# A change to a kernel

A Trainium2 kernel in raw Bass. Each change is traced through the code before it is run; then its result is given, and at the end why.

## The inputs

From the reference program:

~~~python
D_MODEL = 1024
BATCH = 1
SEQ = 256
DEPTH = 1
DEC_BATCH = 8
DEC_SEQ = 8
PAST_LEN = 2048
PAGE_SIZE = 128
MIX_WIDTH = D_MODEL
MOBA_HEADS = 8
MOBA_HEAD_DIM = 64
D_MOBA = MOBA_HEADS * MOBA_HEAD_DIM
MOBA_BLOCK = 256
MOBA_TOPK = 3
Q_BLOCK = 32
ROPE_THETA = 500000.0
ROPE_DIMS = MOBA_HEAD_DIM // 4
GLA_HEADS = 4
GLA_DK = 64
GLA_DV = 128
D_GLA_K = GLA_HEADS * GLA_DK
D_GLA = GLA_HEADS * GLA_DV
GLA_GATE_RANK = 16
GLA_GATE_NORM = 16.0
GLA_CHUNK = 64
D_FF = 2816
N_SUBLAYERS = 3
ALPHA = (2.0 * DEPTH) ** 0.25
BETA = (8.0 * DEPTH) ** -0.25
LN_EPS = 1e-5
RMS_EPS = 1e-6
MIX_COLS = (D_MOBA, D_MOBA, D_MOBA, D_GLA_K, D_GLA_K, D_GLA, D_GLA, GLA_GATE_RANK)
MIX_SPLITS = tuple(int(s) for s in np.cumsum(MIX_COLS)[:-1])
D_MIX_IN = int(sum(MIX_COLS))
kernel_name = 'hybrid_moba_gla_macaron_step'
_drawn_inputs = setup_inputs
def setup_inputs(seed: int = 0) -> dict:
    key = jax.random.key(seed)
    ks = jax.random.split(key, 21)
    n_pages = PAST_LEN // PAGE_SIZE
    n_phys = (DEC_BATCH * n_pages * 5) // 4
    def nrm(k, shape, scale):
        return jax.random.normal(k, shape, jnp.float32) * scale
    page_table = jax.random.permutation(ks[5], n_phys)[:DEC_BATCH * n_pages]
    page_table = page_table.reshape(DEC_BATCH, n_pages).astype(jnp.int32)
    return {
        'x_prompt': nrm(ks[0], (BATCH, SEQ, D_MODEL), 1.0),
        'x_sample': nrm(ks[1], (DEC_BATCH, DEC_SEQ, D_MODEL), 1.0),
        'cache_k': nrm(ks[2], (DEPTH, n_phys, PAGE_SIZE, MOBA_HEADS, MOBA_HEAD_DIM), 1.0),
        'cache_v': nrm(ks[3], (DEPTH, n_phys, PAGE_SIZE, MOBA_HEADS, MOBA_HEAD_DIM), 1.0),
        'state_gla': nrm(ks[4], (DEPTH, DEC_BATCH, GLA_HEADS, GLA_DK, GLA_DV), 1.0),
        'page_table': page_table,
        'c_prompt': nrm(ks[6], (BATCH, D_MODEL), 1.0),
        'c_sample': nrm(ks[7], (DEC_BATCH, D_MODEL), 1.0),
        'w_ada': nrm(ks[8], (DEPTH, D_MODEL, 3 * N_SUBLAYERS * D_MODEL), 0.5 * D_MODEL ** -0.5),
        'b_ada': nrm(ks[9], (DEPTH, 3 * N_SUBLAYERS * D_MODEL), 0.01),
        'ln_g': 1.0 + nrm(ks[10], (DEPTH, N_SUBLAYERS, D_MODEL), 0.01),
        'ln_b': nrm(ks[11], (DEPTH, N_SUBLAYERS, D_MODEL), 0.01),
        'w_ffn1_in': nrm(ks[12], (DEPTH, D_MODEL, 2 * D_FF), D_MODEL ** -0.5),
        'w_ffn1_out': nrm(ks[13], (DEPTH, D_FF, D_MODEL), BETA * D_FF ** -0.5),
        'w_mix_in': nrm(ks[14], (DEPTH, D_MODEL, D_MIX_IN), D_MODEL ** -0.5),
        'w_gk_up': nrm(ks[15], (DEPTH, GLA_GATE_RANK, D_GLA_K), GLA_GATE_RANK ** -0.5),
        'b_gk': nrm(ks[16], (DEPTH, D_GLA_K), 0.1),
        'gla_norm_g': 1.0 + nrm(ks[17], (DEPTH, GLA_DV), 0.01),
        'w_mix_out': nrm(ks[18], (DEPTH, MIX_WIDTH, D_MODEL), BETA * MIX_WIDTH ** -0.5),
        'w_ffn2_in': nrm(ks[19], (DEPTH, D_MODEL, 2 * D_FF), D_MODEL ** -0.5),
        'w_ffn2_out': nrm(ks[20], (DEPTH, D_FF, D_MODEL), BETA * D_FF ** -0.5),
    }
def setup_inputs(seed=0):
    import zlib
    import numpy as np
    out = dict(_drawn_inputs(seed))
    spreads = {}
    factors = {'ln_g': 3.106, 'gla_norm_g': 200.0, 'cache_v': 15.89, 'ln_b': 5.512, 'cache_k': 4.979}
    for name, (base, spread) in spreads.items():
        noise = np.random.default_rng([zlib.crc32(name.encode()), seed]).standard_normal(out[name].shape)
        drawn = base * np.exp(spread * noise) if base else spread * noise
        out[name] = __import__('jax').numpy.asarray(drawn.astype(out[name].dtype))
    for name, factor in factors.items():
        out[name] = (out[name] * factor).astype(out[name].dtype)
    return out
~~~

## The kernel

This version passes the check below. Parts that the changes do not touch are left out, as marked.

~~~python
from contextlib import ExitStack
import numpy as np
import concourse.bass as bass
from concourse import mybir
F32 = mybir.dt.float32
F32R = mybir.dt.float32r
I32 = mybir.dt.int32
ALU = mybir.AluOpType
ACT = mybir.ActivationFunctionType
X_AXIS = mybir.AxisListType.X
P = 128
D = 1024
KT = D // P
S = 256
NB, T = 8, 8
NS = NB * T
N = S + NS
# ... lines 18 to 20 left out
H, HD = 8, 64
HP = H // 2
# ... lines 23 to 44 left out
NCH = 24
SLOT = 2048
R = 4
A1, F1, O1, A2, MI, MO, F2, O2, END = 0, 8, 52, 68, 74, 86, 90, 112, 128
# ... lines 49 to 52 left out
READ = {"F1": 1, "O1": 23, "MI": 31, "MO": 43, "F2": 47, "O2": 69}
# ... lines 54 to 62 left out
def is_ada(n):
    return n < F1 or (F1 <= n < O1 and (n - F1) % 2 == 1) or A2 <= n < MI
# ... lines 65 to 101 left out
        fills += [("kd", 0), ("kd", 1)]
    if k == 15:
        fills += [("sp",)]
    return fills
def key_fills(i, j):
    return [("k", i, j, bi, p) for bi in range(2) for p in range(4)]
# ... lines 108 to 116 stand in the diff
GAPS[8] += [("nv", t) for t in range(3)]
GAPS[10] += [("nvg", t) for t in range(3)]
FILLS = [key for gap in GAPS for key in gap]
IN_MI = len(FILLS)
AT_POINT = {x: x - 4 for x in range(4, 11)} | {x: x + 1 for x in range(11, 19)}
def point_fills(x):
# ... lines 123 to 150 left out
FILL_AT = {key: n for n, key in enumerate(FILLS)}
# ... lines 152 to 155 left out
def place_groups():
    queue, last, buf, before = [(RING_AT[MI] + x) % R for x in range(R)] + [IN_C, IN_H, IN_P], {}, [], []
# ... lines 158 to 170 left out
BANK[FILL_AT[("pick", NPAIR - 1)]] = 7
# ... lines 172 to 187 left out
def dve_through(n):
    return n + 1 - act_through(n)
def v_index(i, bi, g):
    return 8 * i + 4 * bi + g
def shape_constants():
    p = np.arange(P)
    parts = {}
    parts["ident"] = np.eye(P)
# ... lines 196 to 209 stand in the diff
    ang = (pos[None, :] * inv.astype(np.float32)[:, None]).astype(np.float32)
# ... lines 211 to 217 stand in the diff
    parts["reset"] = reset
    q = p[:, None]
    c1 = np.where(np.arange(P)[None] <= q, 0.0, NEG)
    c2 = np.where(np.arange(S)[None] <= q + P, 0.0, NEG)
    parts["causal"] = np.concatenate([c1, c2], 1)
    c_, bi_, hh_, t_ = p // 32, p // 16 % 2, p // 8 % 2, p % 8
    own = np.full((P, NPAIR, NS), NEG)
# ... lines 225 to 228 left out
    parts["own"] = own.reshape(P, -1)
    f = np.arange(4 * HD)[None]
    parts["diag"] = ((f // P == bi_[:, None]) & (f // HD % 2 == hh_[:, None])).astype(float)
    f = np.arange(HP * 2 * T)[None]
    parts["sel"] = ((f // 16 == c_[:, None]) & (f // 8 % 2 == bi_[:, None]) & (f % 8 == t_[:, None])).astype(float)
    tie = (np.arange(NBLK)[None, :] < np.arange(NBLK)[:, None]).astype(float)
    parts["tie"] = np.broadcast_to(tie.reshape(1, -1), (P, NBLK * NBLK))
    j, i = p[:, None], p[None, :]
    masks = [(j // 8 == i // 8) & (j <= i)]
    for hf in (8, 16, 32, 64):
        masks.append((j // (2 * hf) == i // (2 * hf)) & (j // hf % 2 == 0) & (i // hf % 2 == 1))
    parts["gmask"] = np.stack(masks, 1).reshape(P, -1).astype(float)
    parts["bmask"] = (np.arange(NB)[None] == q // T).astype(float)
    at, out = {}, []
    w = 0
    for name, a in parts.items():
        at[name] = (w, w + a.shape[1])
        w += a.shape[1]
        out.append(a)
    return at, np.ascontiguousarray(np.concatenate(out, 1).astype(np.float32))
CAT, CTAB = shape_constants()
# ... lines 250 to 257 left out
def layer_kernel(nc, a, o):
    ctx = ExitStack()
    with ctx:
        def sb(name, shape, dt=F32, where=ctx):
            return where.enter_context(nc.sbuf_tensor(name, shape, dt))
        def sem(name):
            return ctx.enter_context(nc.semaphore(name))
        cst = sb("cst", [P, CTAB.shape[1]])
        def C(name, rows=P):
            lo, hi = CAT[name]
            return cst[0:rows, lo:hi]
# ... lines 269 to 273 left out
        kT = sb("kT", [P, 2, HP, 512])
# ... lines 275 to 295 left out
        zsum = sb("zsum", [P, N])
        rstd = sb("rstd", [P, N])
        eb_kept = sb("eb_kept", [P, 2 * NS])
        sg = sb("sg", [P, 2, N])
        hf = sb("hf", [P, 2, N])
# ... lines 301 to 306 left out
        Qz = sb("Qz", [P, NB, HP, 32])
        knew = sb("knew", [P, HP, NS])
        vnew = sb("vnew", [P, H * HD])
# ... lines 310 to 323 left out
        with ExitStack() as mixer:
            M = sb("M", [P, NCH, N], F32, mixer)
# ... lines 326 to 341 left out
        def raw_view(n):
            if n == MO:
                return M[:, :, :].rearrange("p c n -> p (c n)")[:, 0:SLOT]
            if A2 <= n < A2 + 2:
                return (in_hh, in_hl)[n - A2][:, :]
            return W[:, 0:SLOT] if n == MO + 1 else raw[:, RING_AT[n] % R, :]
        def landing(n):
# ... lines 349 to 355 stand in the diff
        def page_at(b, j):
            if b == IN_H:
                half = (pages_h, pages_l)[j // 2][:, HP:KT, :].rearrange("p c n -> p (c n)")
                return half[:, 512 * (j % 2):512 * (j % 2) + 512]
            if b == IN_M:
                return M[:, :, :].rearrange("p c n -> p (c n)")[:, 512 * j:512 * j + 512]
            if b == IN_W:
                return W[:, 512 * j:512 * j + 512]
            if b == IN_C:
                half = (used_up, M[:, CVG:CVG + 4, :].rearrange("p c n -> p (c n)"))[j // 2]
                return half[:, 512 * (j % 2):512 * (j % 2) + 512]
# ... lines 367 to 372 stand in the diff
            return B[BANK[FILL_AT[key]]][:, :]
        taken = [0]
        def cut(w):
            taken[0] += w
            assert taken[0] <= WORK
            return W[:, taken[0] - w:taken[0]]
# ... lines 379 to 389 left out
        att01 = M[:, CV:CV + 4, :].rearrange("p c n -> p (c n)")[:, 0:512].rearrange("p (h i) -> p h i", h=GH)
# ... lines 391 to 393 left out
        gtmp = M[:, CQG:CQG + 4, :].rearrange("p c n -> p (c n)")
        gsq = [sg[:, 0, :], hf[:, 0, :], sg[:, 1, :], hf[:, 1, :]]
        prob_own, PT_own, om = arow[:, 0, 0:P], arow[:, 0, P:2 * P], arow[:, 1, :]
        qgT, kgT, ggT = M[:, CQG:CQG + 2, :], M[:, CKG:CKG + 2, :], M[:, CGG:CGG + 4, :]
# ... lines 398 to 402 left out
        own_mask = C("own").rearrange("p (i s) -> p i s", i=NPAIR)
        tie_mask = C("tie").rearrange("p (n m) -> p n m", n=NBLK)
        gmask = C("gmask").rearrange("p (l i) -> p l i", l=5)
# ... lines 406 to 414 left out
        act_step, dve_step, pool_step = sem("act_step"), sem("dve_step"), sem("pool_step")
        c_sig, c_silu, c_T, c_ready, c_zero = sem("c_sig"), sem("c_silu"), sem("c_T"), sem("c_ready"), sem("c_zero")
        prm_T, x_T, x_copied = sem("prm_T"), sem("x_T"), sem("x_copied")
        out_read = sem("out_read")
        ada_row, ada_comb, ada_sum = sem("ada_row"), sem("ada_comb"), sem("ada_sum")
        hs_ready, h_ready, hh_ready, hl_ready = sem("hs_ready"), sem("h_ready"), sem("hh_ready"), sem("hl_ready")
        hs_scaled, hs_mult = sem("hs_scaled"), sem("hs_mult")
        sig_ready, g_ready = sem("sig_ready"), sem("g_ready")
        z_ready, zsum_ready = sem("z_ready"), sem("zsum_ready")
# ... lines 424 to 429 stand in the diff
        g_abs, g_ln, g_D, g_e, g_qk = sem("g_abs"), sem("g_ln"), sem("g_D"), sem("g_e"), sem("g_qk")
        g_eb, kd_diff, g_kd, kd_ready, att_ready = (sem("g_eb"), sem("kd_diff"), sem("g_kd"), sem("kd_ready"),
                                                    sem("att_ready"))
        go_sq, go_r, go_o, go_hi, go_done = sem("go_sq"), sem("go_r"), sem("go_o"), sem("go_hi"), sem("go_done")
        rows_zero, s_rows = sem("rows_zero"), sem("affine_rows_landed")
        z_turned, moments, y_root, y_rstd = sem("z_turned"), sem("moments"), sem("y_root"), sem("y_rstd")
# ... lines 436 to 438 left out
        tp_filled, tp_act, tp_dve = sem("tp_filled"), sem("tp_act"), sem("tp_dve")
# ... lines 440 to 469 left out
        def _(sp):
# ... lines 471 to 475 left out
            def wait_used(n):
                kind, i, g, bi = PAGE_GROUPS[n]
                if kind == "k":
                    sp.wait_ge(tp_filled, FILL_AT[("k", i, g, bi, 3)] + 1)
                else:
                    sp.wait_ge(v_used, v_index(i, bi, g) + 1)
            def wait_free(t):
# ... lines 483 to 485 left out
                elif n == MO:
                    wait_used(LAST_GROUP[IN_M])
                elif n == MO + 1:
                    wait_used(LAST_GROUP[IN_W])
                elif MO + 2 <= n < F2 + 2:
                    wait_used(LAST_GROUP[RING_AT[n] % R])
                elif n >= R:
# ... lines 493 to 531 left out
            def load_pages(n):
# ... lines 533 to 541 left out
                elif b == IN_H or b == IN_P:
                    sp.wait_ge(used, MI + 12)
                elif b == IN_C:
                    sp.wait_ge(roped, 8)
                    sp.wait_ge(tp_filled, FILL_AT[("nvg", 2)] + 1)
                elif b == IN_M:
                    sp.wait_ge(tp_filled, FILL_AT[("ps", 7)] + 1)
                elif b == IN_W:
                    sp.wait_ge(stored, 4 * 16)
                    sp.wait_ge(tp_filled, FILL_AT[("go", 3)] + 1)
                else:
                    sp.wait_ge(lo_ready, split_through(MI + 8 + (b - RING_AT[MI]) % R))
# ... lines 554 to 567 left out
            for i in range(11):
# ... lines 569 to 572 left out
                if i == 1:
                    sp.dma_start(cst[:, EARLY:], a["ctab"][:, EARLY:]).then_inc(s_cst, 16)
# ... lines 575 to 620 left out
        def _(pe):
# ... lines 622 to 667 left out
            def early_slot(k):
                t = At(MO + k)
                vh, vl = split_view(wh, t.n0, "wide"), split_view(wl, t.n0, "wide")
                parts = [(c, 0, N) for c in range(HP, KT)] + [(c, 0, S) for c in range(HP)]
# ... lines 672 to 726 left out
            def hidden_out(base, read, hidden_before, between):
                pe.wait_ge(g_ready, hidden_before + 11)
                for i in range(4):
                    for j in range(4):
                        if j % 2 == 0:
                            pe.wait_ge(out_read, i * 2 + (read + j // 2 - 1))
# ... lines 733 to 739 left out
            def norm_mean(s):
# ... lines 741 to 747 left out
                pe.matmul(MEAN, C("mean"), Z[:, KT - 1, :], start=False, stop=True).then_inc(mean_ready, 1)
# ... lines 749 to 795 left out
            pe.wait_ge(out_read, 1)
# ... lines 797 to 811 left out
            for i in range(11):
                for j in range(2):
                    pe.wait_ge(out_read, i * 2 + (READ["F1"] + j - 1))
# ... lines 815 to 832 left out
            pe.wait_ge(out_read, READ["MI"])
            def turn_bank(key):
                n, m = FILL_AT[key], BEFORE[FILL_AT[key]]
                if m is not None:
                    if on_act(FILLS[m]):
                        pe.wait_ge(tp_act, act_through(m))
                    else:
                        pe.wait_ge(tp_dve, dve_through(m))
                return tb(key)
            def wait_act(key):
                pe.wait_ge(tp_act, act_through(FILL_AT[key]))
            def wait_dve(key):
                pe.wait_ge(tp_dve, dve_through(FILL_AT[key]))
# ... lines 846 to 849 left out
            def turn_keys(i, j, bi):
                at = wait_pages(("k", i, j, bi))
                for p in range(4):
# ... lines 853 to 855 left out
                    m.then_inc(tp_filled, 1)
# ... lines 857 to 866 left out
            def own_scores(i):
# ... lines 868 to 872 left out
                m.then_inc(tp_filled, 1)
            def turn_probs(i):
                for q in range(5):
# ... lines 876 to 883 left out
                    m.then_inc(tp_filled, 1)
# ... lines 885 to 905 left out
            def pick_heads(i):
# ... lines 907 to 911 left out
                m.then_inc(tp_filled, 1)
            def prompt_scores(h):
# ... lines 914 to 917 left out
                pe.matmul(bank[:, P:3 * P], q[:, P:S], k_[:, 0:S], start=True, stop=True).then_inc(tp_filled, 1)
            def turn_prompt(h):
# ... lines 920 to 923 left out
                m.then_inc(tp_filled, 1)
            def prompt_values(c):
                bank = turn_bank(("po", c))
                wait_act(("pt", 2 * c + 1))
                for hh in range(2):
                    o_ = bank[HD * hh:HD * hh + HD, :]
                    vs, pT = slice((2 * c + hh) * HD, (2 * c + hh + 1) * HD), ppT[hh]
# ... lines 931 to 933 left out
                m.then_inc(tp_filled, 1)
            def level(lv):
                pe.wait_ge(g_qk, lv + 1)
                banks = [turn_bank(("ga", lv, odd)) for odd in range(2)]
                tiles = (0, 1) if lv < 5 else (0,)
                for t in tiles:
                    t0 = TILES[t][0]
                    i0 = t0 if lv < 5 else P
                    for h in range(GH):
# ... lines 943 to 946 left out
                        if t == tiles[-1] and h >= 2:
                            m.then_inc(tp_filled, 1)
                if lv == 0:
                    banks = [turn_bank(("ga2", odd)) for odd in range(2)]
                    for h in range(GH):
# ... lines 952 to 954 left out
                        if h >= 2:
                            m.then_inc(tp_filled, 1)
            def gla_out(c):
                heads = (2 * c, 2 * c + 1)
                outs = [turn_bank(("go", h)) for h in heads]
# ... lines 960 to 968 left out
                for b in range(NB):
                    bs = slice(S + T * b, S + T * (b + 1))
                    for out, h in zip(outs, heads):
                        rows = slice(GK * (h % 2), GK * (h % 2) + GK)
                        m = pe.matmul(out[:, bs], st[rows, b, c, :], tQ[rows, c, bs], start=False, stop=(b == NB - 1))
                        if b == NB - 1:
                            m.then_inc(tp_filled, 1)
            def group_mean(h):
                bank = turn_bank(("gm", h))
                pe.wait_ge(go_sq, h + 1)
                pe.matmul(bank[:, 0:N], C("gmean"), gsq[h], start=True, stop=True).then_inc(tp_filled, 1)
            def turn_kd():
                bank = turn_bank(("kd", 0))
# ... lines 982 to 986 left out
                m.then_inc(tp_filled, 1)
                bank = turn_bank(("kd", 1))
                for c in range(GP):
                    m = pe.transpose(bank[0:NS, c * P:(c + 1) * P], tK[:, c, S:N], ident)
                m.then_inc(tp_filled, 1)
            def state_prompt():
                bank = turn_bank(("sp",))
# ... lines 994 to 1001 left out
                m.then_inc(tp_filled, 1)
            def state_products(pair):
                bank = B[4 + pair]
                pe.wait_ge(km_ready, 2 * pair + 2)
                if pair < 3:
                    pe.wait_ge(out_read, READ["MO"] + (2 if pair == 0 else 3))
# ... lines 1008 to 1039 left out
            def first_of_mixer():
                t = At(MI)
# ... lines 1042 to 1044 left out
                rg = turn_bank(("rg",))
# ... lines 1046 to 1050 left out
                    m = pe.matmul(rg[0:RANK, 0:N], wrgl[:, k, :], Hh[:, k, :], start=False, stop=(k == KT - 1))
                m.then_inc(tp_filled, 1)
                low_pieces(t, "wide", 0)
            def gates_up():
                wait_act(("rg",))
                pe.wait_ge(mod_ready, 1)
# ... lines 1057 to 1066 stand in the diff
                    for x in range(4):
                        m = pe.transpose(bank[0:tn, x * P:(x + 1) * P], M[:, base + x, t0:t0 + tn], ident)
                    m.then_inc(tp_filled, 1)
            def gap(n):
                if n == 0:
# ... lines 1072 to 1080 stand in the diff
                if n >= 6:
                    level(n - 6)
                if n == 8:
                    pe.wait_ge(out_read, READ["MI"] + 8)
                    turn_back("nv", CV)
                if n == 10:
                    pe.wait_ge(out_read, READ["MI"] + 10)
# ... lines 1088 to 1090 left out
            for n in range(1, 12):
                pe.wait_ge(out_read, READ["MI"] + n - 1)
                pair_slot(At(MI + n), "wide", 2 * (n % 2))
                gap(n)
            pe.wait_ge(out_read, READ["MI"] + 12)
# ... lines 1096 to 1117 left out
            for i in range(NPAIR):
# ... lines 1119 to 1151 left out
                for j in range(4):
# ... lines 1153 to 1157 left out
                    if i == NPAIR - 1 and j == EARLY_SLOT[0]:
                        pe.wait_ge(go_done, 1)
                        wait_dve(("po", HP - 1))
# ... lines 1161 to 1177 left out
            pe.wait_ge(out_read, READ["MO"] + 1)
# ... lines 1179 to 1186 left out
            pe.wait_ge(out_read, READ["F2"])
# ... lines 1188 to 1194 left out
            for i in range(5):
                for j in range(4):
                    pe.wait_ge(out_read, i * 4 + (READ["F2"] + j + 1))
# ... lines 1198 to 1204 left out
            for i in range(4):
                for j in range(4):
                    if j % 2 == 0:
                        pe.wait_ge(out_read, i * 2 + (READ["O2"] + j // 2 - 1))
# ... lines 1209 to 1216 left out
        def _(act):
# ... lines 1218 to 1241 left out
            def norm_squares(s):
                act_(root_probe[:, :], C("eps"), ACT.Sqrt).then_inc(act_step, 1)
# ... lines 1244 to 1247 left out
            def norm_root(s):
                act.wait_ge(sq_used, 4 * s + 4)
                act_(rstd[:, :], VAR, ACT.Sqrt, bias=C("eps")).then_inc(std_ready, 1)
            act.dma_start(crow[0:1, :], a["c_prompt"]).then_inc(s_c, 16)
            act.dma_start(crow[1:NC, :], a["c_sample"]).then_inc(s_c, 16)
            act.dma_start(cst[:, 0:EARLY], a["ctab"][:, 0:EARLY]).then_inc(s_early, 16)
# ... lines 1254 to 1282 left out
            for i in range(11):
                for j in range(2):
                    act.wait_ge(used, F1 + 4 * i + 2 * j + 1)
                    act.wait_ge(out_read, i * 2 + (READ["F1"] + j - 1))
                    act_(sg[:, j, :], B[2 * j][:, 0:N], ACT.Sigmoid).then_inc(sig_ready, 1)
# ... lines 1288 to 1304 left out
            def wait_fill(key):
                act.wait_ge(tp_filled, FILL_AT[key] + 1)
            def keys_act(i, j, bi):
                for p in range(4):
                    key = ("k", i, j, bi, p)
                    if on_act(key):
# ... lines 1311 to 1313 left out
                        else:
                            act.wait_ge(used, MI + 12)
# ... lines 1316 to 1340 left out
            def out_high(i):
                wait_fill(("pick", i))
                act_(Hh[:, 0:HP, S + 2 * T * i:S + 2 * T * (i + 1)],
                     tb(("pick", i))[:, 0:HP * 2 * T].rearrange("p (c s) -> p c s", c=HP)).then_inc(o_hi, 1)
# ... lines 1345 to 1350 left out
            def prompt_high(c):
                wait_fill(("po", c))
                act_(Hh[:, c, 0:S], tb(("po", c))[:, 0:S]).then_inc(po_hi, 1)
            def prompt_turned(h):
# ... lines 1355 to 1357 left out
                act_(ppT[h % 2], tb(("pt", h))[:, 0:3 * P]).then_inc(tp_act, 1)
# ... lines 1359 to 1366 left out
            def mix(k):
# ... lines 1368 to 1380 left out
                if k in (13, 14):
                    for h in (2 * (k - 13), 2 * (k - 13) + 1):
                        wait_fill(("go", h))
                        act_(gsq[h], tb(("go", h))[:, 0:N], ACT.Square).then_inc(go_sq, 1)
                if k == 14:
                    act.wait_ge(stored, 4 * 16)
                    wait_fill(("kd", 0))
                    act_(kdn[:, 0:2, :], tb(("kd", 0)).rearrange("p (t f) -> p t f", t=2)).then_inc(tp_act, 1)
                    wait_fill(("kd", 1))
                    act_(kdn[0:NS, 2, :], tb(("kd", 1))[0:NS, 0:256]).then_inc(tp_act, 1)
# ... lines 1391 to 1394 left out
                if k == 15:
                    act.wait_ge(tp_dve, dve_through(FILL_AT[("gm", GH - 1)]))
                    step(act_(gv, gv, ACT.Ln))
                    act_(gv, gv, ACT.Exp, scale=-0.5).then_inc(go_r, 1)
                if k == 18:
                    act.wait_ge(go_o, 1)
                    act.wait_ge(v_used, v_index(2, 0, 3) + 1)
                    act_(Hh[:, HP:KT, :].rearrange("p c n -> p (c n)"), gtmp).then_inc(go_hi, 1)
            def turned_back(name, dst):
                for t, (_, tn) in enumerate(TILES):
                    wait_fill((name, t))
                    if name == "nv" and t == 2:
                        act_(vnew[0:NS, :], tb((name, t))[0:NS, :]).then_inc(new_ready, 1)
                    act_(dst[0:tn, t, :], tb((name, t))[0:tn, :]).then_inc(tp_act, 1)
            for n in range(12):
                act.wait_ge(used, MI + n + 1)
                c, b0 = 2 * MI_TILES[n], 2 * (n % 2)
                if n < 10:
                    act_(M[:, c, :], B[b0][:, 0:N]).then_inc(act_step, 1)
                    step.k += 1
                    act_(M[:, c + 1, :], B[b0 + 1][:, 0:N]).then_inc(out_read, 1)
                    high(At(MI + n + 2))
                else:
                    for h in range(2):
                        act_(M[:, c + h, :], B[b0 + h][:, 0:N], ACT.Sigmoid).then_inc(mi_sig, 1)
                if n == 0:
                    wait_fill(("rg",))
                    act_(hf[0:RANK, 0, :], tb(("rg",))[0:RANK, 0:N]).then_inc(tp_act, 1)
# ... lines 1423 to 1428 left out
                if n == 4:
                    act.wait_ge(roped, 4)
# ... lines 1431 to 1438 left out
                if n == 5:
                    act.wait_ge(roped, 8)
                    act_(knew[:, :, :], M[:, CK:CK + HP, S:N]).then_inc(new_ready, 1)
# ... lines 1442 to 1449 left out
            for odd in range(2):
                wait_fill(("ga", 5, odd))
                act_(att01.rearrange("p (h two) i -> p two h i", two=2)[:, odd],
                     tb(("ga", 5, odd))[:, 0:2 * P].rearrange("p (h i) -> p h i", h=GP)).then_inc(tp_act, 1)
# ... lines 1454 to 1516 left out
            act.wait_ge(tp_act, act_through(FILL_AT[("kd", 1)]))
# ... lines 1518 to 1529 left out
            for k in range(2):
                act.wait_ge(used, F2 + k + 1)
                act_(sg[:, k, :], B[2 * k][:, 0:N], ACT.Sigmoid).then_inc(sig_ready, 1)
                high(At(F2 + k + 2))
            for i in range(5):
                for j in range(4):
                    act.wait_ge(used, At(F2 + 2 + j, i, 4)(lambda m: m + 1))
                    act.wait_ge(out_read, i * 4 + (READ["F2"] + j + 1))
                    act_(sg[:, j % 2, :], B[2 * (j % 2)][:, 0:N], ACT.Sigmoid).then_inc(sig_ready, 1)
# ... lines 1539 to 1544 left out
            act_(token_shift[:, 0:1], C("eps"), ACT.Sqrt).then_inc(act_step, 1)
            act.wait_ge(moments, 1)
            act_(token_rstd[:, :], token_mv[:, :, 1], ACT.Sqrt, bias=C("eps")).then_inc(y_root, 1)
# ... lines 1548 to 1554 left out
        def _(dve):
# ... lines 1556 to 1566 left out
            def strip_sum(unit):
# ... lines 1568 to 1576 left out
                dve.tensor_reduce(mod[:, 4 * pair:4 * pair + 4, :], src, X_AXIS, ALU.add).then_inc(ada_sum, 1)
# ... lines 1578 to 1608 left out
            def sample_shift(s, lo, hi):
                ds = (scaled if s else Z)[:, lo:hi, S:N].rearrange("p k (b t) -> p k b t", b=NB)
                dve.wait_ge(hs_mult, 2 * s + 1 + (1 if lo else 0))
                dve.tensor_tensor(ds, ds, samples(3 * s)[:, lo:hi], ALU.add).then_inc(hs_ready, 1)
# ... lines 1613 to 1677 left out
            def residual(k, bank, g, last, done):
# ... lines 1679 to 1690 left out
                if last:
                    m.then_inc(out_read, 1)
                    dve.wait_ge(out_read, done)
# ... lines 1694 to 1697 left out
            def norm(s):
# ... lines 1699 to 1703 left out
                for j in (2, 3):
                    dve.wait_ge(sq_ready, 4 * s + j + 1)
                    dve.tensor_tensor(sq[:, j, 0, :], sq[:, j, 0, :], sq[:, j, 1, :], ALU.add).then_inc(sq_sum, 1)
# ... lines 1707 to 1709 left out
            def hidden(k, j, read):
                step(dve.tensor_tensor(hf[:, j, :], sg[:, j, :], B[2 * j][:, 0:N], ALU.mult))
                dve.tensor_tensor(hf[:, j, :], hf[:, j, :], B[2 * j + 1][:, 0:N], ALU.mult).then_inc(out_read, 1)
                dve.wait_ge(out_read, read)
# ... lines 1714 to 1718 left out
                dve.tensor_tensor(gl, hf[:, j, :], f32(gh), ALU.subtract).then_inc(g_ready, 1)
# ... lines 1720 to 1723 left out
            dve.tensor_copy(prmT[:, :], B[1][:, 0:NPRM]).then_inc(out_read, 1)
            dve.wait_ge(out_read, 1)
# ... lines 1726 to 1773 left out
            def wait_fill(key):
                dve.wait_ge(tp_filled, FILL_AT[key] + 1)
            def wait_act(key):
                dve.wait_ge(tp_act, act_through(FILL_AT[key]))
            def keys_dve(i, j, bi):
                for p in range(4):
                    key = ("k", i, j, bi, p)
                    if not on_act(key):
# ... lines 1782 to 1784 left out
                        dve.tensor_copy(kT[:, bi, :, p * P:(p + 1) * P], tb(key).rearrange("p (c s) -> p c s", c=HP)
                                        ).then_inc(tp_dve, 1)
            def block_values(i, j):
                dve.wait_ge(s_out, 2 * (4 * i + j) + 2)
                src = B[j % 2][:, :].rearrange("p (n k) -> p n k", n=2)
                dve.tensor_reduce(gate[:, 2 * j:2 * j + 2], src, X_AXIS, ALU.add).then_inc(dve_step, 1)
                step.k += 1
                dve.tensor_reduce(bmax[:, 2 * j:2 * j + 2], src, X_AXIS, ALU.max).then_inc(s_dve, 1)
            def own(i):
# ... lines 1794 to 1796 left out
                dve.tensor_tensor(dst, tb(("own", i))[:, 0:NS], own_mask[:, i, :], ALU.add).then_inc(tp_dve, 1)
                dve.wait_ge(tp_dve, dve_through(n))
                dve.tensor_reduce(bmax[:, NBLK:NBLK + 1], dst, X_AXIS, ALU.max).then_inc(own_ready, 1)
            def choose(i):
                dve.wait_ge(dve_step, step.base + step.k)
# ... lines 1802 to 1823 left out
            def probs_dve(i, q):
# ... lines 1825 to 1831 left out
                dve.tensor_copy(dst, src).then_inc(tp_dve, 1)
# ... lines 1833 to 1839 left out
            def out_low(i):
                dve.wait_ge(o_hi, i + 1)
                ts = slice(S + 2 * T * i, S + 2 * T * (i + 1))
                dve.tensor_tensor(Hl[:, 0:HP, ts], tb(("pick", i))[:, 0:HP * 2 * T].rearrange("p (c s) -> p c s", c=HP),
                                  f32(Hh[:, 0:HP, ts]), ALU.subtract).then_inc(tp_dve, 1)
            def prompt_max(h):
# ... lines 1846 to 1850 left out
                dve.tensor_tensor(pr, tb(("ps", h))[:, 0:3 * P], C("causal"), ALU.add).then_inc(tp_dve, 1)
                dve.wait_ge(tp_dve, dve_through(n))
                dve.tensor_reduce(m_[:, 0:1], pr[:, 0:P], X_AXIS, ALU.max).then_inc(dve_step, 1)
                step.k += 1
                step(dve.tensor_reduce(m_[:, 1:2], pr[:, P:3 * P], X_AXIS, ALU.max))
                dve.tensor_scalar(m_[:, 2:4], m_[:, 0:2], -HD ** -0.5, None, ALU.mult).then_inc(ps_max, 1)
            def prompt_norm(h):
# ... lines 1858 to 1860 left out
                dve.tensor_scalar(pr[:, 0:P], pr[:, 0:P], m_[:, 6:7], None, ALU.mult).then_inc(dve_step, 1)
                step.k += 1
                dve.tensor_scalar(pr[:, P:3 * P], pr[:, P:3 * P], m_[:, 7:8], None, ALU.mult).then_inc(ps_norm, 1)
            def prompt_low(c):
                dve.wait_ge(po_hi, c + 1)
                dve.tensor_tensor(Hl[:, c, 0:S], tb(("po", c))[:, 0:S], f32(Hh[:, c, 0:S]), ALU.subtract
                                  ).then_inc(tp_dve, 1)
# ... lines 1868 to 1884 left out
            def level_qk(lv):
                ns = N if lv == 0 else S
                dve.wait_ge(g_e, lv + 1)
                dve.scalar_tensor_tensor(out=tQ[:, :, 0:ns], in0=qgT[:, :, 0:ns], scalar=PS, in1=tE[:, :, 0:ns],
                                         op0=ALU.mult, op1=ALU.mult).then_inc(dve_step, 1)
# ... lines 1890 to 1892 left out
                dve.wait_ge(dve_step, step.base + step.k)
            def level_masks(lv):
                mk = gmask[:, lv, :].unsqueeze(1).unsqueeze(1).broadcast_to([P, 2, GP, P])
                dst = att[:, 0:2, :, :]
                for odd in range(2):
                    n = FILL_AT[("ga", lv, odd)]
                    wait_fill(("ga", lv, odd))
                    src = tb(("ga", lv, odd)).rearrange("p (t h i) -> p t h i", t=2, h=GP)
                    to = (masked if lv else dst).rearrange("p t (h two) i -> p two t h i", two=2)[:, odd]
                    dve.tensor_tensor(to, src, mk, ALU.mult).then_inc(tp_dve, 1)
                    dve.wait_ge(tp_dve, dve_through(n))
                if lv == 0:
                    mk = gmask[0:NS, 0, 0:NS].unsqueeze(1).broadcast_to([NS, GP, NS])
                    for odd in range(2):
                        wait_fill(("ga2", odd))
                        src = tb(("ga2", odd))[0:NS, 0:2 * P].rearrange("p (h i) -> p h i", h=GP)[:, :, 0:NS]
                        to = att[0:NS, 2, :, 0:NS].rearrange("p (h two) i -> p two h i", two=2)[:, odd]
                        dve.tensor_tensor(to, src, mk, ALU.mult).then_inc(tp_dve, 1)
                    dve.wait_ge(tp_dve, dve_through(FILL_AT[("ga2", 1)]))
                    dve.sem_inc(att_ready, 1)
                else:
                    dve.tensor_tensor(dst, dst, masked, ALU.add).then_inc(att_ready, 1)
                    dve.wait_ge(att_ready, lv + 1)
            def gla_scaled(h):
# ... lines 1917 to 1919 left out
                dve.scalar_tensor_tensor(out=gtmp[:, N * h:N * (h + 1)], in0=tb(("go", h))[:, 0:N],
                                         scalar=prmT[:, ng:ng + 1], in1=ggT[:, h, :], op0=ALU.mult, op1=ALU.mult
                                         ).then_inc(tp_dve, 1)
            def gla_var(h):
                wait_fill(("gm", h))
                dve.tensor_scalar(gv[:, N * h:N * (h + 1)], tb(("gm", h))[:, 0:N], RMS_EPS, None, ALU.add
                                  ).then_inc(tp_dve, 1)
            def state_new(b):
                dve.wait_ge(st_out, b // 2 + 1)
                for c in range(GP):
                    at = 256 * (b % 2) + c * GV
                    m = dve.scalar_tensor_tensor(out=st[:, b, c, :], in0=st[:, b, c, :],
                                                 scalar=eb[:, c, T * b + T - 1:T * b + T],
                                                 in1=B[4 + b // 2][:, at:at + GV], op0=ALU.mult, op1=ALU.add)
                m.then_inc(st_new, 1)
            def mix(k):
# ... lines 1936 to 1967 left out
                if k == 19:
                    dve.wait_ge(go_hi, 1)
                    dve.tensor_tensor(Hl[:, HP:KT, :].rearrange("p c n -> p (c n)"), gtmp,
                                      f32(Hh[:, HP:KT, :]).rearrange("p c n -> p (c n)"), ALU.subtract
                                      ).then_inc(go_done, 1)
            b_gk = PRM_AT["b_gk"]
            def gates_in():
                for c in range(GP):
                    wait_fill(("z", c))
                    dve.tensor_scalar(tD[:, c, :], tb(("z", c))[:, 0:N], prmT[:, b_gk + c:b_gk + c + 1], None, ALU.add
                                      ).then_inc(tp_dve, 1)
                dve.wait_ge(tp_dve, dve_through(FILL_AT[("z", 1)]))
# ... lines 1980 to 1990 stand in the diff
                step(dve.tensor_scalar(tD[:, :, :], tD[:, :, :], 0.0, None, ALU.min))
                step(dve.tensor_tensor(tD[:, :, :], tD[:, :, :], tQ[:, :, :], ALU.subtract))
                for c in range(GP):
                    step(dve.tensor_tensor_scan(bb[:, c, :], C("reset"), tD[:, c, :], 0.0, ALU.mult, ALU.add))
            for n in range(12):
                if n == 1:
# ... lines 1997 to 2002 left out
                if n < 10:
                    low(At(MI + n + 2))
                else:
                    for h in range(2):
                        dve.wait_ge(mi_sig, 2 * (n - 10) + h + 1)
                        c = 2 * MI_TILES[n] + h
                        m = dve.tensor_tensor(M[:, c, :], M[:, c, :], B[2 * (n % 2) + h][:, 0:N], ALU.mult)
                        if h:
                            m.then_inc(out_read, 1)
                            dve.wait_ge(out_read, READ["MI"] + n + 1)
# ... lines 2013 to 2020 left out
                if n == 5:
                    dve.wait_ge(out_read, READ["MI"] + 6)
# ... lines 2023 to 2104 left out
            for k in range(4):
                if k < 2:
                    dve.wait_ge(mo_whole, k + 1)
                elif k == 2:
# ... lines 2109 to 2114 left out
                residual(2 * k + 1, B[MO_BANKS[k] + 1], 5, True, READ["MO"] + k + 1)
# ... lines 2116 to 2122 left out
            for k in range(2):
                dve.wait_ge(sig_ready, FC + k + 1)
                hidden(k, k, READ["F2"] + k + 1)
                low(At(F2 + k + 2))
            for i in range(5):
                for j in range(4):
# ... lines 2129 to 2131 left out
                    hidden(i * 4 + (2 + j), j % 2, i * 4 + (READ["F2"] + 3 + j))
# ... lines 2133 to 2137 left out
            for i in range(3):
                for j in range(4):
                    if j % 2:
                        dve.wait_ge(used, At(O2 + j, i, 4)(lambda m: m + 1))
                        residual(i * 2 + j // 2, B[j // 2], 8, True, i * 2 + (READ["O2"] + j // 2 + 1))
# ... lines 2143 to 2145 left out
            residual(6, B[0], 8, True, READ["O2"] + 7)
            low(At(O2 + 15))
            def token_stats(part):
                dve.wait_ge(z_turned, (4, 7, 8)[part])
                for t, (t0, tn) in enumerate(TILES):
                    dve.bn_stats(stat[0:tn, t, part, :], Y_BANKS[3 * (part > 0) + t][0:tn, STAT_COLS[part]]
                                 ).then_inc(dve_step, 1)
# ... lines 2153 to 2157 left out
            residual(7, B[1], 8, True, READ["O2"] + 8)
            token_stats(2)
            dve.wait_ge(dve_step, step.base + step.k)
            for t, (t0, tn) in enumerate(TILES):
                m = dve.bn_aggr(token_mv[0:tn, t, :], stat[0:tn, t, :, :].rearrange("p s x -> p (s x)"))
                if t < 2:
                    m.then_inc(dve_step, 1)
# ... lines 2165 to 2167 left out
            dve.wait_ge(dve_step, step.base + step.k)
# ... lines 2169 to 2173 left out
            for n, (half, t) in enumerate(Y_GROUPS):
                if n not in Y_ON_POOL:
# ... lines 2176 to 2179 left out
                    dve.scalar_tensor_tensor(out=xn[0:tn, t, fs], in0=xn[0:tn, t, fs],
                                             scalar=token_rstd[0:tn, t:t + 1], in1=b_rows[0:tn, fs],
                                             op0=ALU.mult, op1=ALU.add).then_inc(y_dve, 1)
        @block.gpsimd
        def _(pool):
# ... lines 2185 to 2191 left out
            def sum_tiles(s):
# ... lines 2193 to 2196 left out
                step(pool.tensor_copy(zsum[:, :], Z[:, 0, :]))
                for k in range(1, KT - 2):
                    pool.wait_ge(z_ready, KT * s + k + 1)
                    m = pool.tensor_tensor(zsum[:, :], zsum[:, :], Z[:, k, :], ALU.add)
                    if k < KT - 3:
                        step(m)
# ... lines 2203 to 2214 stand in the diff
            pool.wait_ge(tp_act, act_through(FILL_AT[("nv", 2)]))
            pool.dma_start(o["v_prompt"].rearrange("(t p) f -> p t f", p=P), vn[:, 0:2, :]).then_inc(stored, 16)
            pool.dma_start(o["v_sample"], vn[0:NS, 2, :]).then_inc(stored, 16)
            pool.wait_ge(tp_act, act_through(FILL_AT[("sp",)]))
            pool.dma_start(o["gla_prompt"].rearrange("(c h) k v -> (h k) c v", h=2), stp).then_inc(stored, 16)
            sum_tiles(1)
# ... lines 2221 to 2224 left out
            for m, n in enumerate(Y_ON_POOL):
# ... lines 2226 to 2230 left out
                pool.tensor_tensor(xn[0:tn, t, fs], xn[0:tn, t, fs], b_rows[0:tn, fs], ALU.add).then_inc(y_pool, 1)
_OUTS = {
    "y_prompt": ((S, D), (1, S, D)), "y_sample": ((NS, D), (NB, T, D)),
    "k_prompt": ((S, H * HD), (1, 1, S, H, HD)), "v_prompt": ((S, H * HD), (1, 1, S, H, HD)),
    "gla_prompt": ((GH, GK, GV), (1, 1, GH, GK, GV)),
    "k_sample": ((NS, H * HD), (1, NB, T, H, HD)), "v_sample": ((NS, H * HD), (1, NB, T, H, HD)),
    "gla_sample": ((NB * GH, GK, GV), (1, NB, GH, GK, GV)),
}
_SHAPES = {
    "x_prompt": (S, D), "x_sample": (NS, D), "cache_k": (NPHYS, PAGE, H * HD), "cache_v": (NPHYS, PAGE, H * HD),
# ... lines 2241 to 2245 left out
def kernel(**inputs):
# ... lines 2247 to 2250 left out
    for name, shape in _SHAPES.items():
        v = np.ascontiguousarray(inputs[name]).reshape(shape)
# ... lines 2253 to 2261 left out
~~~

## The check

Each version is built for the chip and then run in the instruction-level simulator with its race detector on. The run must end, and the outputs must be finite and agree with the reference within bounds. A version can fail by a data race, a semaphore race, a deadlock, NaN or inf, wrong values, a read of memory that it has not written, or a refusal by the build. The simulator fills memory that was never written with NaN and refuses most reads of bytes that still belong to an earlier tile.

## Change 1, to the kernel above

~~~diff
--- before.py
+++ after.py
@@ -108,9 +108,7 @@
 PAGE_GROUPS = [("k", 0, j, bi) for j in range(4) for bi in range(2)]
 GAPS = [[] for _ in range(12)]
 GAPS[0] = [("rg",)]
-GAPS[1] = [("z", 0), ("z", 1), ("rot", 0), ("rot", 1)]
-for _p in range(1, 4):
-    GAPS[1 + _p] = [("rot", 2 * _p), ("rot", 2 * _p + 1)]
+GAPS[1] = [("z", 0), ("z", 1)]
 GAPS[5] = [("nk", t) for t in range(3)]
 for _lv in range(6):
     GAPS[6 + _lv] += mix_fills(7 + _lv)
@@ -196,14 +194,6 @@
     parts["mean"] = np.full((P, P), 1.0 / D)
     parts["gmean"] = np.full((P, P), 1.0 / GV)
     parts["eps"] = np.full((P, 1), LN_EPS)
-    rot = np.zeros((P, P))
-    for m in range(P):
-        d = m % HD
-        if d < 8:
-            rot[m + 8, m] = -1.0
-        elif d < 16:
-            rot[m - 8, m] = 1.0
-    parts["rot"] = rot
     half = 8
     inv = np.float32(500000.0) ** (-np.arange(half, dtype=np.float32) / np.float32(half))
     pos = np.concatenate([np.arange(S), np.tile(PAST + np.arange(T), NB)]).astype(np.float32)
@@ -211,7 +201,8 @@
     cos, sin = np.ones((P, N)), np.zeros((P, N))
     for m in range(P):
         if m % HD < 16:
-            cos[m], sin[m] = np.cos(ang[m % 8]), np.sin(ang[m % 8])
+            cos[m], sin[m] = np.cos(ang[m % 8]), np.sin(ang[m % 8]) * (-1.0 if m % HD < 8 else 1.0)
+    parts["spare"] = np.zeros((P, 64))
     parts["cos"], parts["sin"] = cos, sin
     reset = np.ones((P, N))
     reset[:, [0] + [S + T * b for b in range(NB)]] = 0.0
@@ -349,7 +340,7 @@
             if A2 <= n < A2 + 2:
                 return landed_a2[n - A2]
             return landed_mo[n - MO] if MO <= n < MO + 2 else landed[RING_AT[n] % R]
-        used_up = cst[:, CAT["rot"][0]:CAT["reset"][1]]
+        used_up = cst[:, CAT["spare"][0]:CAT["reset"][1]]
         def masked_keys(b):
             room = Qz[:, :, :, :].rearrange("p b c s -> p (b c s)") if b < 4 else used_up
             return room[0:NS, 256 * (b % 4):256 * (b % 4) + 256]
@@ -367,6 +358,8 @@
             if b == IN_P:
                 return PT[:, 4 * j:4 * j + 4, :].rearrange("p k s -> p (k s)")
             return ring[:, 4 * b + j, :]
+        def neighbour(c):
+            return (sg[:, 0, :], sg[:, 1, :], hf[:, 1, :], zsum[:, :])[c % 4]
         def late_out(k):
             return (B[OB], tb(("pick", NPAIR - 1)))[k][0:NS, 0:256]
         def tb(key):
@@ -424,6 +417,7 @@
         mean_ready, d_ready, sq_ready, sq_used = sem("mean_ready"), sem("d_ready"), sem("sq_ready"), sem("sq_used")
         std_ready = sem("std_ready")
         rg_hi, rg_lo, mi_sig = sem("rg_hi"), sem("rg_lo"), sem("mi_sig")
+        swapped, swap_zero = [sem(f"swapped_{i}") for i in range(4)], sem("swap_zero")
         roped, mod_ready = sem("roped"), sem("mod_ready")
         new_ready = sem("new_ready")
         ps_max, ps_exp, ps_norm, po_hi = sem("ps_max"), sem("ps_exp"), sem("ps_norm"), sem("po_hi")
@@ -1057,10 +1051,6 @@
                 for c in range(GP):
                     pe.matmul(turn_bank(("z", c))[:, 0:N], wgk[:, c * P:(c + 1) * P], hf[0:RANK, 0, :], start=True,
                               stop=True).then_inc(tp_filled, 1)
-            def rotate(c):
-                pe.wait_ge(out_read, READ["MI"] + c // 2 + 1)
-                pe.matmul(turn_bank(("rot", c))[:, 0:N], C("rot"), M[:, c, :], start=True, stop=True
-                          ).then_inc(tp_filled, 1)
             def turn_back(name, base):
                 for t, (t0, tn) in enumerate(TILES):
                     bank = turn_bank((name, t))
@@ -1072,9 +1062,6 @@
                     ada_turn(8)
                 if n == 1:
                     gates_up()
-                if 1 <= n <= 4:
-                    rotate(2 * n - 2)
-                    rotate(2 * n - 1)
                 if n == 5:
                     pe.wait_ge(roped, 8)
                     turn_back("nk", CK)
@@ -1980,11 +1967,11 @@
                 dve.scalar_tensor_tensor(out=tE[:, :, :], in0=tD[:, :, :], scalar=-1.0, in1=tD[:, :, :], op0=ALU.mult,
                                          op1=ALU.max).then_inc(g_abs, 1)
             def rope(c):
-                wait_fill(("rot", c))
-                dve.tensor_tensor(hf[:, 1, :], tb(("rot", c))[:, 0:N], C("sin"), ALU.mult).then_inc(tp_dve, 1)
+                dve.wait_ge(swapped[c % 4], 64 * (c // 4 + 1))
+                dve.tensor_tensor(neighbour(c), neighbour(c), C("sin"), ALU.mult).then_inc(dve_step, 1)
+                step.k += 1
                 step(dve.tensor_tensor(M[:, c, :], M[:, c, :], C("cos"), ALU.mult))
-                dve.wait_ge(tp_dve, dve_through(FILL_AT[("rot", c)]))
-                dve.tensor_tensor(M[:, c, :], M[:, c, :], hf[:, 1, :], ALU.add).then_inc(roped, 1)
+                dve.tensor_tensor(M[:, c, :], M[:, c, :], neighbour(c), ALU.add).then_inc(roped, 1)
                 dve.wait_ge(roped, c + 1)
             def gates_out():
                 dve.wait_ge(g_ln, 1)
@@ -2203,12 +2190,25 @@
                 m.then_inc(zsum_ready, 1)
             sum_tiles(0)
             pool.wait_ge(sq_used, 4)
+            pool.memset(sg[:, :, :], 0.0).then_inc(swap_zero, 1)
+            pool.wait_ge(swap_zero, 1)
+            pool.memset(hf[:, 1, :], 0.0).then_inc(swap_zero, 1)
+            pool.wait_ge(swap_zero, 2)
+            pool.memset(zsum[:, :], 0.0).then_inc(swap_zero, 1)
+            pool.wait_ge(swap_zero, 3)
             step(pool.memset(vgn[NS:P, 2, :], 0.0))
             pool.memset(att[NS:P, 2, :, :], 0.0).then_inc(rows_zero, 1)
             pool.wait_ge(rows_zero, 1)
             pool.wait_ge(ada_comb, len(UNITS))
             pool.memset(prob_own[:, NS:P], 0.0).then_inc(pad_zero, 1)
             pool.wait_ge(pad_zero, 2)
+            for c in range(2 * HP):
+                pool.wait_ge(out_read, READ["MI"] + c // 2 + 1)
+                if c >= 4:
+                    pool.wait_ge(roped, c - 3)
+                for row in (0, 8, HD, HD + 8):
+                    pool.dma_start(neighbour(c)[row:row + 8, :], M[row ^ 8:(row ^ 8) + 8, c, :]
+                                   ).then_inc(swapped[c % 4], 16)
             pool.wait_ge(tp_act, act_through(FILL_AT[("nk", 2)]))
             pool.dma_start(o["k_prompt"].rearrange("(t p) f -> p t f", p=P), kn[:, 0:2, :]).then_inc(stored, 16)
             pool.dma_start(o["k_sample"], kn[0:NS, 2, :]).then_inc(stored, 16)
~~~

### Trace

1. Hunks in order.
- GAPS: the eight ("rot", c) fills leave FILLS. FILL_AT, BEFORE and the tp_filled and tp_dve counts shift.
- shape_constants: part "rot" (128 columns) goes. sin is negated on rows m % 64 < 8. A 64-column "spare" part is placed before cos.
- used_up starts at CAT["spare"].
- neighbour(c) maps c % 4 to sg[:,0], sg[:,1], hf[:,1], zsum, each [128, 320] fp32.
- New semaphores: swapped_0..3 and swap_zero.
- PE: rotate and its calls in gap(1..4) are removed.
- DVE rope(c) waits on swapped, multiplies neighbour(c) by sin in place and adds it into M[:, c].
- Pool: three memsets after sq_used 4, then 8 × 4 SBUF-to-SBUF DMAs from M into neighbour(c).

2. Arithmetic. The old product is out[m] = sum_k rot[k,m]·M[k]. That gives -M[m+8] for d < 8 and +M[m-8] for 8 ≤ d < 16. The new DMAs put M[row ^ 8 ..] into row: 0←8, 8←0, 64←72, 72←64. With sin negated for d < 8 the products are the same. The other rows hold the memset's 0, and 0·0 stays 0 on both uses of each buffer, so no unwritten bytes reach M.

3. used_up width. Before: 128 + 3·320 = 1088. After: 64 + 960 = 1024. page_at takes `half[:, 512 * (j % 2):512 * (j % 2) + 512]`, up to column 1024. masked_keys takes up to 256·3 + 256 = 1024. Both fit exactly. The line defining EARLY is left out.

4. swapped counts. Each c adds 4·16 = 64 to swapped[c % 4], and rope waits for `64 * (c // 4 + 1)`: c=0 needs 64 on swapped_0, c=3 needs 64 on swapped_3, c=4 needs 128 on swapped_0, c=7 needs 128 on swapped_3. The Trainium skill, "DMA: Bandwidth & Descriptors", warns that DMAs sharing a semaphore can fill a partial count early. Here each wait is the full sum of everything issued on that semaphore. The second batch is held by `pool.wait_ge(roped, c - 3)`, so c=4 issues only after rope(0) passed its wait for 64. That same wait covers rope(c-4)'s last read of the buffer.

5. M[:, c]. ACT writes `M[:, c, :]` and then `M[:, c + 1, :]`, the second with out_read. Pool waits `READ["MI"] + c // 2 + 1`, which is 32, 32, 33, 33, 34, 34, 35, 35, the same values rotate used. The DMA reads finish before rope's in-place cos multiply, because the swapped wait stands ahead of it on DVE. Inside rope, the sin multiply increments dve_step with `step.k += 1`, and the following step(...) counts both. The body of step is left out; block_values and prompt_max use the same pairing, which indicates a wait for the cumulative count before the final add.

6. Deadlock? Pool's loop follows `pool.wait_ge(ada_comb, len(UNITS))` and pad_zero 2. PE runs `ada_turn(8)` in gap(0), before slot 1. The PE lines that raise ada_comb, and the Pool line that raises pad_zero to 1, are left out. The loop itself depends on out_read 32..35 from ACT's n = 0..3 and on roped 1..4. ACT waits for roped only at n == 4 and n == 5, after those increments. PE waits for roped 8 in gap(5). The printed waits form no cycle.

7. Memsets against earlier users. All three follow `pool.wait_ge(sq_used, 4)`, the end of norm 0's squares on PE. The FFN1 accesses to sg and hf precede g_ready, hidden_out, the residuals and the norm. zsum is read by norm_mean(0), whose mean leads to the squares. These accesses lie behind sq_used 4. Whether `sq` shares bytes with sg or hf is not printed. The swap_zero waits order the memsets ahead of the DMAs on the same queue. ACT's `hf[0:RANK, 0, :]` write is to hf[:,0], which the memsets and DMAs do not touch.

8. Later users of the four buffers. gsq = sg0, hf0, sg1, hf1 is written by ACT at mix 13 and 14. That comes after `act.wait_ge(roped, 8)` at n == 5, so it is ordered behind all DMAs and ropes. sum_tiles(1) writes zsum on Pool after `pool.wait_ge(tp_act, act_through(FILL_AT[("nk", 2)]))`. That fill needs `pe.wait_ge(roped, 8)`, so the write is ordered after rope(7). Do tD, tE, tQ or bb share bytes with sg or zsum during the gates? Their definitions are left out; the printed `cut` hands out work space from W.

9. Waits removed with rotate, first set: turn_bank waits. BANK and BEFORE derive from FILLS, so the remaining fills get recomputed predecessors. IN_MI and FILL_AT are also computed. `BANK[FILL_AT[("pick", NPAIR - 1)]] = 7` is keyed by name. DVE loses `wait_fill(("rot", c))`. Its reads of C("sin") and C("cos") need s_cst; the wait on it is in lines left out.

10. Waits removed with rotate, second set: `pe.wait_ge(out_read, READ["MI"] + c // 2 + 1)`. In gap(n) this was 31 + n. The slot loop waits `READ["MI"] + n - 1` before pair_slot(n), which writes banks 2·(n % 2) and the next, last read by ACT at n-2. ACT's n-2 raises out_read to 31 + n - 1, so that wait alone protects the banks. Slot 1 writes B2 and B3 after 31, slot 2 writes B0 and B1 after 32, slot 5 after 35. In gap(5), turn_back("nk", CK) reads M behind roped 8, which covers the ACT writes through Pool's waits and the DMAs.

11. Can out_read be met by different increments? During n < 10 only ACT raises it, each time after `act.wait_ge(used, MI + n + 1)`. Pool is a new waiter on values with a single producer in ACT's FIFO order. The counts are unchanged.

12. Legality. The DMAs go SBUF to SBUF from the GpSimd queue, 8 partitions × 1280 contiguous bytes, with partitions taken from dim 0 and no cast. The four destinations per c are disjoint rows. The memsets target SBUF. The tensor_tensor inputs all start at partition 0. Five semaphores are added to the printed set.

13. Weighing. No printed line shows a fault in values, counts or order. The riskiest new accesses are the second-round DMA writes into neighbour(c) and the DMA reads of M before the in-place cos multiply. The first are closed by `pool.wait_ge(roped, c - 3)` and the second by `dve.wait_ge(swapped[c % 4], 64 * (c // 4 + 1))`. The remaining risk lies in left-out lines: the source of ada_comb and pad_zero relative to rope, and aliases of sg or zsum. The forecast is a pass.

Verdict before the run: it passes the check (chance of passing: 66 in 100).

### Result

The version passed the check. It also gave the right result on a Trainium2 chip.

## Why change 1 passed

A near version failed with a data race:

~~~text
RaceCondition: Serialization hazard (Pool instruction with Q7 core 4 writing SBUF partitions 64-79 then Pool instruction with Q7 core 0 writing SBUF partitions 64-79): the earlier instruction is Pool instruction #17 and engine Pool is only synchronized with Pool instructions through #14 when the current instruction issues; two Q7 cores both reading, or both writing, the same 16 SBUF partitions at the same time can corrupt data and hang the Pool engine (seen on trn2 hardware). Make the Pool engine wait for the earlier instruction's completion before it issues the current one.
Earlier instruction:
[cut]
~~~

From that version to this one:

~~~diff
--- before.py
+++ after.py
@@ -2192,6 +2192,9 @@
             pool.wait_ge(sq_used, 4)
             pool.memset(sg[:, :, :], 0.0).then_inc(swap_zero, 1)
+            pool.wait_ge(swap_zero, 1)
             pool.memset(hf[:, 1, :], 0.0).then_inc(swap_zero, 1)
+            pool.wait_ge(swap_zero, 2)
             pool.memset(zsum[:, :], 0.0).then_inc(swap_zero, 1)
+            pool.wait_ge(swap_zero, 3)
             step(pool.memset(vgn[NS:P, 2, :], 0.0))
             pool.memset(att[NS:P, 2, :, :], 0.0).then_inc(rows_zero, 1)
@@ -2200,5 +2203,4 @@
             pool.memset(prob_own[:, NS:P], 0.0).then_inc(pad_zero, 1)
             pool.wait_ge(pad_zero, 2)
-            pool.wait_ge(swap_zero, 3)
             for c in range(2 * HP):
                 pool.wait_ge(out_read, READ["MI"] + c // 2 + 1)
~~~

The most fragile place is the run of Pool memsets. The three new ones cover all 128 partitions. The next, `pool.memset(vgn[NS:P, 2, :], 0.0)`, starts at partition 64.

The deciding rule comes from the message: two Q7 cores must not write the same 16 partitions at once, so Pool must wait for the earlier instruction to complete. On trn2 this has been seen to corrupt data and hang the engine, as the message says; no chip run of the near version is shown. The near version placed `pool.wait_ge(swap_zero, 3)` only ahead of the DMA loop. Pool was synchronized through #14 and the earlier instruction was #17, which fits three unwaited memsets. The pair is likely the `zsum` memset on core 4 and the `vgn` memset on core 0. Here `pool.wait_ge(swap_zero, 3)` stands between them. In the original kernel `pool.wait_ge(sq_used, 4)` likely protected that memset.

The Trainium skill, "GPSIMD Engine Reference", says consecutive Pool instructions are no barrier between cores.

The swap holds through `dve.wait_ge(swapped[c % 4], 64 * (c // 4 + 1))`, the full count of four DMAs at 16, and through `pool.wait_ge(roped, c - 3)` before a buffer is reused.

The trace in hindsight. The forecast was right, but it missed the nearest risk. Steps 4 and 5 decided it by closing the DMA reuse and the reads of M. Step 7 credited the swap_zero waits only with ordering the memsets ahead of the DMAs. It never looked at the next Pool instruction, the `vgn[NS:P, 2, :]` memset, and step 13 left that pair out of its ranking. Steps 3, 5, 6, 7, 8 and 9 rested on left-out lines: EARLY, the body of step, ada_comb and pad_zero, the reads of zsum, aliases of sg and zsum, and the s_cst wait. The pass settles those doubts for this version.

To carry over. When Pool instructions are added next to another Pool write that starts at a different partition, such as a 128-partition memset before one that starts at partition 64, check that a completion wait stands between the two, not only ahead of the later consumer of the data.
